# A change to a kernel

A Trainium2 kernel in Tile. Each change is traced through the code before it is run; then its result is given, and at the end why.

## The reference

~~~python
import jax, jax.numpy as jnp
from jax import lax
import numpy as np
D_MODEL = 1024
BATCH = 1
SEQ = 2048
DEPTH = 1
GRID_W = 64
N_HEADS = 8
N_KV_HEADS = 2
HEAD_DIM = 64
GQA_GROUP = N_HEADS // N_KV_HEADS
ATTN_WIDTH = N_HEADS * HEAD_DIM
KV_WIDTH = N_KV_HEADS * HEAD_DIM
LRU_WIDTH = D_MODEL - ATTN_WIDTH
LRU_BLOCKS = 8
LRU_BLOCK = LRU_WIDTH // LRU_BLOCKS
LRU_C = 8.0
LRU_CONV_W = 4
D_FF = 3 * D_MODEL
FFN_CONV_W = 3
Q_BLOCK = 128
ROPE_THETA = 10000.0
EPS = 1e-6
IN_WIDTH = ATTN_WIDTH + 2 * KV_WIDTH + 2 * LRU_WIDTH
kernel_name = "hymba_attn_rglru_convffn_encoder"
def rms_norm(x, g):
    xf = x.astype(jnp.float32)
    y = xf * lax.rsqrt(jnp.mean(xf * xf, axis=-1, keepdims=True) + EPS)
    return (y * g.astype(jnp.float32)).astype(x.dtype)
def depthwise_conv(x, w, b, left, right):
    y = lax.conv_general_dilated(
        x, w[:, None, :].astype(x.dtype), window_strides=(1,), padding=[(left, right)],
        dimension_numbers=("NWC", "WIO", "NWC"), feature_group_count=x.shape[-1])
    return y + b.astype(x.dtype)
def rope_1d(x, pos):
    d = x.shape[-1]
    inv_freq = 1.0 / (ROPE_THETA ** (jnp.arange(0, d, 2, dtype=jnp.float32) / d))
    ang = pos.astype(jnp.float32)[:, None] * inv_freq[None, :]
    cos = jnp.cos(ang)[None, :, None, :]
    sin = jnp.sin(ang)[None, :, None, :]
    xf = x.astype(jnp.float32)
    x1, x2 = xf[..., : d // 2], xf[..., d // 2:]
    return jnp.concatenate([x1 * cos - x2 * sin, x2 * cos + x1 * sin], axis=-1).astype(x.dtype)
def axial_rope(x, row, col):
    half = x.shape[-1] // 2
    return jnp.concatenate([rope_1d(x[..., :half], row), rope_1d(x[..., half:], col)], axis=-1)
def block_attention(q, k, v):
    B, S = q.shape[0], q.shape[1]
    nb = S // Q_BLOCK
    qg = q.reshape(B, nb, Q_BLOCK, N_KV_HEADS, GQA_GROUP, HEAD_DIM).transpose(1, 0, 2, 3, 4, 5)
    def one_block(qb):
        s = jnp.einsum("bqkgd,bskd->bkgqs", qb, k).astype(jnp.float32)
        p = jax.nn.softmax(s, axis=-1).astype(v.dtype)
        return jnp.einsum("bkgqs,bskd->bqkgd", p, v)
    o = lax.map(one_block, qg)
    return o.transpose(1, 0, 2, 3, 4, 5).reshape(B, S, ATTN_WIDTH)
def _linear_combine(left, right):
    a1, b1 = left
    a2, b2 = right
    return a1 * a2, a2 * b1 + b2
def rg_lru(xc, wa, ba, wx, bx, lam, reverse):
    B, S, _ = xc.shape
    xf = xc.astype(jnp.float32)
    xb = xf.reshape(B, S, LRU_BLOCKS, LRU_BLOCK)
    r = jax.nn.sigmoid(jnp.einsum("bshi,hij->bshj", xb, wa.astype(jnp.float32)) + ba.astype(jnp.float32))
    i = jax.nn.sigmoid(jnp.einsum("bshi,hij->bshj", xb, wx.astype(jnp.float32)) + bx.astype(jnp.float32))
    r = r.reshape(B, S, LRU_WIDTH)
    i = i.reshape(B, S, LRU_WIDTH)
    log_a = LRU_C * r * jax.nn.log_sigmoid(lam.astype(jnp.float32))
    a = jnp.exp(log_a)
    mult = jnp.sqrt(-jnp.expm1(2.0 * log_a))
    start = S - 1 if reverse else 0
    mult = jnp.where((jnp.arange(S) == start)[None, :, None], 1.0, mult)
    b = mult * i * xf
    _, h = lax.associative_scan(_linear_combine, (a, b), reverse=reverse, axis=1)
    return h
def setup_inputs(seed: int = 0) -> dict:
    key = jax.random.key(seed)
    ks = jax.random.split(key, 32)
    f32 = jnp.float32
    def nrm(k, shape, scale):
        return jax.random.normal(k, shape, f32) * scale
    def gain(k, shape):
        return 1.0 + 0.02 * jax.random.normal(k, shape, f32)
    def lam_init(k):
        u = jax.random.uniform(k, (DEPTH, LRU_WIDTH), f32, 0.9, 0.999)
        a = u ** (1.0 / LRU_C)
        return jnp.log(a) - jnp.log1p(-a)
    L = DEPTH
    return {
        "x": jax.random.normal(ks[0], (BATCH, SEQ, D_MODEL), f32),
        "norm1_g": gain(ks[1], (L, D_MODEL)),
        "w_in": nrm(ks[2], (L, D_MODEL, IN_WIDTH), D_MODEL ** -0.5),
        "q_norm_g": gain(ks[3], (L, HEAD_DIM)),
        "k_norm_g": gain(ks[4], (L, HEAD_DIM)),
        "lru_conv_w": nrm(ks[5], (L, LRU_CONV_W, LRU_WIDTH), LRU_CONV_W ** -0.5),
        "lru_conv_b": nrm(ks[6], (L, LRU_WIDTH), 0.01),
        "wa_f": nrm(ks[7], (L, LRU_BLOCKS, LRU_BLOCK, LRU_BLOCK), LRU_BLOCK ** -0.5),
        "ba_f": nrm(ks[8], (L, LRU_BLOCKS, LRU_BLOCK), 0.01),
        "wx_f": nrm(ks[9], (L, LRU_BLOCKS, LRU_BLOCK, LRU_BLOCK), LRU_BLOCK ** -0.5),
        "bx_f": nrm(ks[10], (L, LRU_BLOCKS, LRU_BLOCK), 0.01),
        "lam_f": lam_init(ks[11]),
        "wa_b": nrm(ks[12], (L, LRU_BLOCKS, LRU_BLOCK, LRU_BLOCK), LRU_BLOCK ** -0.5),
        "ba_b": nrm(ks[13], (L, LRU_BLOCKS, LRU_BLOCK), 0.01),
        "wx_b": nrm(ks[14], (L, LRU_BLOCKS, LRU_BLOCK, LRU_BLOCK), LRU_BLOCK ** -0.5),
        "bx_b": nrm(ks[15], (L, LRU_BLOCKS, LRU_BLOCK), 0.01),
        "lam_b": lam_init(ks[16]),
        "w_out": nrm(ks[17], (L, D_MODEL, D_MODEL), D_MODEL ** -0.5),
        "norm2_g": gain(ks[18], (L, D_MODEL)),
        "w_up": nrm(ks[19], (L, D_MODEL, 2 * D_FF), D_MODEL ** -0.5),
        "up_conv_w": nrm(ks[20], (L, FFN_CONV_W, 2 * D_FF), FFN_CONV_W ** -0.5),
        "up_conv_b": nrm(ks[21], (L, 2 * D_FF), 0.01),
        "w_down": nrm(ks[22], (L, D_FF, D_MODEL), D_FF ** -0.5),
        "final_g": gain(ks[23], (D_MODEL,)),
    }
def reference(x, norm1_g, w_in, q_norm_g, k_norm_g, lru_conv_w, lru_conv_b,
              wa_f, ba_f, wx_f, bx_f, lam_f, wa_b, ba_b, wx_b, bx_b, lam_b,
              w_out, norm2_g, w_up, up_conv_w, up_conv_b, w_down, final_g):
    B, S, _ = x.shape
    rows = S // GRID_W
    row = jnp.repeat(jnp.arange(rows, dtype=jnp.int32), GRID_W)
    col = jnp.tile(jnp.arange(GRID_W, dtype=jnp.int32), rows)
    splits = [ATTN_WIDTH, ATTN_WIDTH + KV_WIDTH, ATTN_WIDTH + 2 * KV_WIDTH,
              ATTN_WIDTH + 2 * KV_WIDTH + LRU_WIDTH]
    for l in range(DEPTH):
        h = rms_norm(x, norm1_g[l])
        z = h @ w_in[l]
        q, k, v, xr, yr = jnp.split(z, splits, axis=-1)
        q = rms_norm(q.reshape(B, S, N_HEADS, HEAD_DIM), q_norm_g[l])
        k = rms_norm(k.reshape(B, S, N_KV_HEADS, HEAD_DIM), k_norm_g[l])
        q = axial_rope(q, row, col) * (HEAD_DIM ** -0.5)
        k = axial_rope(k, row, col)
        v = v.reshape(B, S, N_KV_HEADS, HEAD_DIM)
        attn_out = block_attention(q, k, v)
        xc = depthwise_conv(xr, lru_conv_w[l], lru_conv_b[l], 2, 1)
        h_fwd = rg_lru(xc, wa_f[l], ba_f[l], wx_f[l], bx_f[l], lam_f[l], False)
        h_bwd = rg_lru(xc, wa_b[l], ba_b[l], wx_b[l], bx_b[l], lam_b[l], True)
        lru_out = ((h_fwd + h_bwd) * jax.nn.gelu(yr.astype(jnp.float32))).astype(x.dtype)
        mixed = jnp.concatenate([attn_out, lru_out], axis=-1) @ w_out[l]
        x = x + mixed
        h = rms_norm(x, norm2_g[l])
        u = depthwise_conv(h @ w_up[l], up_conv_w[l], up_conv_b[l], 1, 1)
        gate, val = jnp.split(u, 2, axis=-1)
        x = x + (jax.nn.gelu(gate) * val) @ w_down[l]
    return rms_norm(x, final_g)
_drawn_inputs = setup_inputs
def setup_inputs(seed=0):
    import zlib
    import numpy as np
    out = dict(_drawn_inputs(seed))
    spreads = {}
    factors = {'norm1_g': 4.126,
     'q_norm_g': 8.0,
     'k_norm_g': 8.0,
     'ba_f': 43.027,
     'bx_f': 40.27,
     'ba_b': 47.772,
     'bx_b': 43.629,
     'norm2_g': 11.763,
     'up_conv_b': 22.38,
     'final_g': 8.447}
    for name, (base, spread) in spreads.items():
        noise = np.random.default_rng([zlib.crc32(name.encode()), seed]).standard_normal(out[name].shape)
        drawn = base * np.exp(spread * noise) if base else spread * noise
        out[name] = __import__('jax').numpy.asarray(drawn.astype(out[name].dtype))
    for name, factor in factors.items():
        out[name] = (out[name] * factor).astype(out[name].dtype)
    return out
~~~

## The kernel

This version passes the check below. Parts that the changes do not touch are left out, as marked.

~~~python
import math
from contextlib import ExitStack
import numpy as np
import concourse.bass as bass
import concourse.tile as tile
from concourse import mybir
from concourse._compat import with_exitstack
F32 = mybir.dt.float32
F32R = mybir.dt.float32r
BF16 = mybir.dt.bfloat16
I32 = mybir.dt.int32
AF = mybir.ActivationFunctionType
ALU = mybir.AluOpType
AX = mybir.AxisListType
PSUM = bass.MemoryType.PSUM
DRAM = bass.MemoryType.DRAM
S = 2048
D = 1024
KT = 8
# ... lines 20 to 23 left out
CT = 4
FT = 24
# ... lines 26 to 31 left out
def advance(g, n):
    for _ in range(n):
        next(g, None)
def tail_part(g, n):
    for _ in range(n):
        next(g, None)
        yield
def chain(*gens):
    for g in gens:
        yield from g
def run_all(*streams):
    live = [[g, 0, n] for g, n in streams if g is not None]
    while live:
        live.sort(key=lambda s: (s[1] + 1) / s[2])
        s = live[0]
        try:
            next(s[0])
            s[1] += 1
        except StopIteration:
            live.remove(s)
# ... lines 52 to 59 left out
    for _ in main:
        pass
@with_exitstack
def block_kernel(ctx, tc, x, g1, wqkv, wxy, qkg, rope, cw, cb, wg, bg, lam, w_out, g2,
                 w_up, ucw, ucb, w_down, gf, ident, out):
    nc = tc.nc
    ACT, DVE, POOL, PE, SP = nc.scalar, nc.vector, nc.gpsimd, nc.tensor, nc.sync
    def dma(out, in_, eng=SP):
        eng.dma_start(out=raw_bits(out), in_=raw_bits(in_))
    const = ctx.enter_context(tc.tile_pool(name="const", bufs=1))
    dram = ctx.enter_context(tc.tile_pool(name="dram", bufs=1, space=DRAM))
# ... lines 71 to 81 left out
    g_d = [dram.tile([128, S], F32, name=f"g_d{f}") for f in range(FT)]
# ... lines 83 to 89 left out
        for _ in range(3):
            newton(v, y, t)
        return y
    def inv_sqrt(pool, ss, n, scale, tag):
        v = pool.tile([128, n], F32, tag=f"{tag}v", name=f"{tag}v")
        y = pool.tile([128, n], F32, tag=f"{tag}y", name=f"{tag}y")
        t = pool.tile([128, n], F32, tag=f"{tag}t", name=f"{tag}t")
        ACT.activation(out=y, in_=ss, func=AF.Sqrt, scale=scale, bias=eps_s)
        DVE.tensor_scalar(v, ss, scale, EPS, ALU.mult, ALU.add)
        DVE.reciprocal(out=y, in_=y)
        newton(v, y, t)
        return y
    def newton(v, y, t):
        DVE.tensor_tensor(out=t, in0=y, in1=y, op=ALU.mult)
        DVE.scalar_tensor_tensor(out=t, in0=t, scalar=-0.5, in1=v, op0=ALU.mult, op1=ALU.mult)
        DVE.scalar_tensor_tensor(out=y, in0=t, scalar=1.5, in1=y, op0=ALU.add, op1=ALU.mult)
    def split(hi, lo, src, e_hi, e_lo):
        if e_hi is ACT:
            ACT.activation(out=hi, in_=src, func=AF.Copy)
        elif e_hi is POOL:
            POOL.tensor_scalar(hi, src, 1.0, 1.0, ALU.mult, ALU.mult)
        else:
            DVE.tensor_copy(hi, src)
        e_lo.tensor_tensor(out=lo, in0=src, in1=f32(hi), op=ALU.subtract)
# ... lines 114 to 127 left out
    with tc.manual_schedule():
# ... lines 129 to 133 left out
        def opener(stack, side="left"):
            def pool(name, bufs, **kw):
                return stack.enter_context(tc.tile_pool(name=name, bufs=bufs, side=side, **kw))
            return pool
# ... lines 138 to 140 left out
        xp = pool("xp", 4)
# ... lines 142 to 150 left out
        rawp = pool("b_raw", 2)
        phy = ExitStack()
        wyp = opener(phy, "right")("b_wy", 1)
        xt, hT = {}, {}
# ... lines 155 to 160 left out
        def inv_rms0():
            for r in range(4):
                y = rstd1[:, r:r + 1]
                ss = t2p.tile([128, 2], F32, tag="ss", name="ss")
# ... lines 165 to 169 left out
        def prep(b, first, eng):
            for r0 in (0, 2):
                if first:
                    ss = t2p.tile([128, 2], F32, tag="ss", name="ss")
# ... lines 174 to 186 left out
        def trans(b, after, on_dve=()):
# ... lines 188 to 260 left out
        def lru_conv(s, e, b, ct):
# ... lines 262 to 264 left out
            src = lambda j: xr[b, ct][:, o + j - 2:o + j - 2 + n]
# ... lines 266 to 343 left out
        def lru_of(b):
            todo = [(s, e, {}) for s, e in pieces[b]]
            while todo:
                s, e, xcs = todo.pop(0)
                ahead = None
                if todo:
                    s2, e2, xcs2 = todo[0]
# ... lines 351 to 353 left out
        phx = ExitStack()
# ... lines 355 to 359 left out
        def load_w(ct):
            wp = wxp if ct < CT else wyp
            if ct in (2, 3):
                raw = [gyp.tile([128, 512], F32, tag="gy", name="raw").rearrange("p (a b) -> p a b", b=128)
                       for _ in range(2)]
                for j in range(2):
                    dma(out=raw[j], in_=wxy[ct][:, j * 4:j * 4 + 4, :])
            else:
                t = rawp.tile([128, KT, 128], F32, tag="raw", name="raw")
                dma(out=t, in_=wxy[ct])
                raw = [t[:, 0:4], t[:, 4:8]]
            hi = wp.tile([128, KT, 128], F32R, name=f"wx_hi{ct}")
            lo = wp.tile([128, KT, 128], F32R, name=f"wx_lo{ct}")
            wx[ct] = hi, lo
            return raw
        def split_w(ct, raw, e_hi=POOL, e_lo=POOL):
# ... lines 376 to 440 left out
        raw = [load_w(0)]
        dma(out=idn, in_=ident)
        dma(out=g1_s, in_=g1)
        raw += [load_w(ct) for ct in (1, 2, 3)]
        for t, src in ((cw_s, cw), (cb_s, cb), (lam_s, lam), (bg_s, bg), (g2_s, g2)):
# ... lines 446 to 462 left out
        raws = []
        more = iter([(slice(k, k + 2), slice(0, 512)) for k in range(0, KT, 2)]
                    + [(slice(k, k + 4), slice(512, 768)) for k in range(0, KT, 4)])
        def load_raw():
            cut = next(more, None)
            if cut:
                w = cut[1].stop - cut[1].start
                raws.append(rawp.tile([128, 1024 // w, w], F32, tag="raw", name="raw"))
# ... lines 471 to 492 left out
        with ExitStack() as ph:
            pool = opener(ph)
            wp = pool("a_w", 1)
            s1 = pool("a_s1", 1)
            sp_ = pool("a_s", 2)
# ... lines 498 to 524 left out
            def kv_proj(b, tg=None):
# ... lines 526 to 529 left out
                def mm(r, k):
# ... lines 531 to 533 left out
                    for n, (lh, rh) in enumerate(((hi, wk_hi), (hi, wk_lo), (lo, wk_hi))):
                        PE.matmul(ps[r], lhsT=lh[:, r * 128:(r + 1) * 128], rhs=rh[:, k, :],
                                  start=k == 0 and n == 0, stop=k == KT - 1 and n == 2)
                def done(r):
                    sq = s1.tile([128, 128], F32, tag="sqk", name="sq")
# ... lines 539 to 544 left out
                    DVE.tensor_tensor(out=vhl[:, r, :, 0:64], in0=vps, in1=f32(vhl[:, r, :, 64:128]), op=ALU.subtract)
                    if r == 3:
                        dma(out=v_d[b], in_=vhl)
                        zk_t[b, "y"] = inv_sqrt(sp_, ssk, 8, 1.0 / HD, "r8")
                yield from products(4, mm, done, tg)
            def to_dram(zs, d, pp=None, tp=None, via=False, fp=None):
                if tp is None:
# ... lines 552 to 554 left out
                t = (pp or sp_).tile([128, 2, 512], F32R, tag="plo" if pp else "t", name="t")
                if via:
                    f = fp or sp_.tile([128, 512], F32, tag="sq", name="tf")
                    ACT.activation(out=f, in_=tp, func=AF.Copy)
                    ACT.activation(out=t[:, 0], in_=f, func=AF.Copy)
                    POOL.tensor_tensor(out=t[:, 1], in0=f, in1=f32(t[:, 0]), op=ALU.subtract)
                else:
                    split(t[:, 0], t[:, 1], tp, ACT, DVE)
                dma(out=d.rearrange("e p q -> p e q"), in_=t)
            def k_rope(b, tab):
# ... lines 565 to 567 left out
                t2 = sp_.tile([128, 4, KV, HD], F32, tag="sq", name="t2")
# ... lines 569 to 580 left out
            def q_proj(b, tg=None):
                ssq = sp_.tile([128, 32], F32, tag="ssq", name="ssq")
                zq_t[b] = []
                ps = {}
                def mm(r, k):
# ... lines 586 to 588 left out
                    for n, (lh, rh) in enumerate(((hi, wq_hi), (hi, wq_lo), (lo, wq_hi))):
                        PE.matmul(ps[r], lhsT=lh[:, r * 128:(r + 1) * 128], rhs=rh[:, k, :],
                                  start=k == 0 and n == 0, stop=k == KT - 1 and n == 2)
                def done(r):
                    sq = sp_.tile([128, 512], F32, tag="sq", name="sq")
# ... lines 594 to 598 left out
                    zq_t[b].append(z)
                    if r % 2:
                        zq_t[b, r // 2] = (rsqrt if b == 3 else inv_sqrt)(sp_, ssq[:, r * 8 - 8:r * 8 + 8], 16, 1.0 / HD, "r16")
                yield from products(4, mm, done, tg)
            def q_post(b, tab):
                for r0 in (0, 2):
                    y = zq_t[b, r0 // 2].rearrange("p (r h o) -> p r h o", r=2, o=1)
                    zs = [zq_t[b][r].rearrange("p (h d) -> p h d", d=HD) for r in (r0, r0 + 1)]
                    t2 = [sp_.tile([128, 8, HD], F32, tag="sq", name="t2") for _ in range(2)]
                    e1 = e2 = (POOL, POOL if (b, r0) == (0, 2) else DVE)
                    for i, z in enumerate(zs):
                        e1[i].tensor_tensor(out=z, in0=z, in1=y[:, i].to_broadcast([128, 8, HD]), op=ALU.mult)
                    for i, e in enumerate(e2):
# ... lines 612 to 615 left out
                    for i, z in enumerate(zs):
# ... lines 617 to 626 left out
            def idle(n):
                for _ in range(n):
# ... lines 629 to 637 left out
            ps_k = None
# ... lines 639 to 643 left out
            phr.close()
            rpool = opener(phk, "right")
            kvp = rpool("c_kv", 1)
            kc_ = rpool("c_k", 1)
            qp = rpool("c_q", 3)
            zps.append(opener(phz, "right")("a_z2", 4))
            phq = ExitStack()
            ps_k = opener(phq, "right")("a_pk", 2, space=PSUM)
            hpx.append(opener(phh)("a_hx", 1))
# ... lines 653 to 713 left out
            for b in (2, 1):
                weave(q_proj(b, trans(b, b - 1)), 16,
                      (chain(k_rope(b + 1, tabs[b + 1]), k_out(b + 1), q_post(b + 1, tabs[b + 1])), 4, 0, 16))
# ... lines 717 to 720 left out
            phq.close()
            ps_mx = opener(phk, "right")("c_pmx", 1, space=PSUM)
            ps_k = None
            load_q(0)
            load_q(1)
            weave(kv_proj(0, trans(0, None)), 16,
                  (chain(k_rope(1, tabs[1]), k_out(1), q_post(1, tabs[1])), 4, 0, 12))
# ... lines 728 to 730 left out
            weave(q_proj(0), 16, (k_rope(0, tabs[0]), 1, 0, 1), (chain(k_out(0), load_k(0), q_out(1)), 6, 3, 8),
                  (pre, 4, 2, 6), (pre, 4, 9, 16), (post, 1, 10, 11))
            advance(post, 1)
            max_row(0)
            run_all((pre, 4))
            phh.close()
        phx.close()
        ph1.close()
        phw = ExitStack()
        pool = opener(phw)
# ... lines 741 to 744 left out
        wo_hi = wop.tile([128, KT, D], F32R, name="wo_hi")
        wo_lo = wop.tile([128, KT, D], F32R, name="wo_lo")
        stb = wop.tile([128, CT], F32, name="stb")
        def split_wo():
            for k in range(KT):
                raw = lp.tile([128, D], F32, tag="l", name="raw")
                dma(out=raw, in_=w_out[:, k, :])
                yield
                ACT.activation(out=wo_hi[:, k, :], in_=raw, func=AF.Copy)
                yield
                for j in range(4):
                    cols = slice(j * 256, j * 256 + 256)
                    POOL.tensor_tensor(out=wo_lo[:, k, cols], in0=raw[:, cols], in1=f32(wo_hi[:, k, cols]),
                                       op=ALU.subtract)
# ... lines 759 to 763 left out
        def mix_parts(v):
            cols = slice(v * 256, (v + 1) * 256)
            def load(ct):
                t = lp.tile([128, 4, 256], F32, tag="l", name="l")
                dma(out=t, in_=lru_d[ct][:, :, cols])
                return t
            def parts(pool, src, t):
                m = mix_tile(pool, t)
                hi, lo = m[:, 0:256], m[:, 256:512]
                split(hi, lo, src, ACT, DVE)
                return hi, lo
            ld = [load(0), load(1)]
            c, half = divmod(v, 2)
            early = ops_[-1] is not lp
            if early:
# ... lines 779 to 791 left out
            for ct in (0, 1):
                lru_part(ct)
                ld.append(load(ct + 2))
                yield
            if not early:
# ... lines 797 to 805 left out
            if early:
# ... lines 807 to 810 left out
        with ExitStack() as ph:
            pool = opener(ph)
# ... lines 813 to 817 left out
            ps_ab = pool("c_pab", 1, space=PSUM)
            ps_s = pool("c_ps", 2, space=PSUM)
# ... lines 820 to 831 left out
            def prob(m):
                if m >= 8 * NU:
                    return
                ps = sps.pop(m)
# ... lines 836 to 840 left out
            def prob_lo(m):
                p, p_hi = pfs.pop(m)
                p_lo = plp.tile([128, 2, 512], F32R, tag="plo", name="plo")
                DVE.tensor_tensor(out=p_lo, in0=p, in1=f32(p_hi), op=ALU.subtract)
# ... lines 845 to 853 left out
            def pv_lo(m):
                u, i = divmod(m, 8)
                p_hi, p_lo = probs.pop(m)
# ... lines 857 to 863 left out
            def finish(u):
# ... lines 865 to 870 left out
                else:
                    pool = fp if half else fp2
                    e = pool.tile([128, 512], F32, tag=f"a{half}", name="fa")
                    z = pool.tile([128, 512], F32, tag=f"b{half}", name="fb")
                ACT.activation(out=e, in_=pa.pop(u), func=AF.Copy)
                yield
                ACT.activation(out=z[0:65], in_=pb.pop(u), func=AF.Copy)
# ... lines 878 to 888 left out
                e0, y, z0 = parts.pop((c, p))
# ... lines 890 to 916 left out
            def attention():
# ... lines 918 to 921 left out
                for m in range(8 * NU):
# ... lines 923 to 934 left out
                    for g in ends:
                        next(g, None)
                    if m in LATE:
                        next(late)
                    if m == LATE[-1] + 1:
                        phz.close()
                        fp2 = opener(phk, "right")("c_f2", 2)
# ... lines 942 to 956 left out
                pv_lo(m - 1)
                for g in ends:
                    yield from g
                yield from finish(NU - 1)
            att = attention()
            advance(att, 40)
            run_all((split_wo(), 48), (tail_part(att, 212), 212))
            run_all((att, 10), (mix_parts(2 * NB - 1), 7))
        phk.close()
        phb, pht, phs, phf = ExitStack(), ExitStack(), ExitStack(), ExitStack()
        pool = opener(phb)
        ops_.append(pool("d_o", 1))
        mlps[0] = pool("d_ml0", 1)
# ... lines 970 to 976 stand in the diff
        phx = ExitStack()
        axp = opener(phx, "right")("e_ax", 1)
        rpool = opener(pht, "right")
        xp = rpool("d_x", 5)
        hs = rpool("d_hs", 4)
# ... lines 982 to 988 stand in the diff
                dma(out=xt[n], in_=x[n * 128:(n + 1) * 128, :])
        def emit_out(v):
            ss = sp_.tile([128, 2], F32, tag="ss", name="ss")
            x1t[v] = []
            for r in range(2):
                n0 = 2 * v + 1 - r
                rows = slice((1 - r) * 128, (2 - r) * 128)
                ps = [ps_m.tile([128, 512], F32, tag="po", name="po") for _ in range(2)]
                x1 = xt.pop(n0)
                for i in range(2):
                    n = 0
                    for k in (4, 5, 6, 7, 0, 1, 2, 3):
                        hi, lo = mix[v, k]
                        for lh, rh in ((hi, wo_hi), (hi, wo_lo), (lo, wo_hi)):
                            PE.matmul(ps[i], lhsT=lh[:, rows], rhs=rh[:, k, i * 512:(i + 1) * 512],
                                      start=n == 0, stop=n == 23)
                            n += 1
                        if k % 2:
                            yield
                    cols = slice(i * 512, i * 512 + 512)
                    DVE.tensor_tensor(out=x1[:, cols], in0=ps[i], in1=x1[:, cols], op=ALU.add)
                junk = sp_.tile([128, D], BF16, tag="junk", name="junk")
                ACT.activation(out=junk, in_=x1, func=AF.Square, accum_out=ss[:, r:r + 1])
# ... lines 1012 to 1018 stand in the diff
            w = 3
            a, y, b, rr = (hs.tile([128, 512], F32, tag="st", name="fl") for _ in range(4))
            sc = sp_.tile([128, 8], F32, tag="sc", name="sc")
            dma(out=sc, in_=sig_d[w].rearrange("h (p q) -> (h p) q", q=8))
            for half in range(2):
                rows = slice(half * 64, half * 64 + 64)
                for i, t in enumerate((a, y, b)):
                    dma(out=t[rows], in_=last_d[half, i * 64:i * 64 + 64])
            yield
            DVE.reciprocal(out=sc, in_=sc)
            POOL.tensor_tensor(out=a, in0=a, in1=y, op=ALU.add)
            POOL.tensor_tensor(out=a, in0=a, in1=b, op=ALU.add)
            yield
# ... lines 1032 to 1035 left out
            yield
            POOL.tensor_tensor(out=a, in0=a, in1=rr, op=ALU.mult)
            yield
            dma(out=o_d[0][3], in_=a)
        def emit_h2(v):
            src = x1t.pop(v)
            for k0 in range(0, KT, 2):
                tp = ps_t[-1].tile([128, 2, 256], F32, tag="tp", name="tp")
                for j in range(2):
                    for r in range(2):
                        PE.transpose(tp[:, j, (1 - r) * 128:(2 - r) * 128],
                                     src[r][:, (k0 + j) * 128:(k0 + j + 1) * 128], idn)
                t = hs.tile([128, 2, 256], F32, tag="st", name="st")
                ACT.activation(out=t[:, 0], in_=tp[:, 0], func=AF.Copy, scale=g2_s[:, k0:k0 + 1])
# ... lines 1050 to 1061 stand in the diff
                raw = rawp.tile([128, KT, 128], F32, tag="raw", name="raw")
# ... lines 1063 to 1102 stand in the diff
            yield s2, POOL
            POOL.tensor_tensor(out=a21, in0=a11, in1=a21, op=ALU.subtract)
# ... lines 1105 to 1130 stand in the diff
                next(last, None)
            h2_ = emit_h2(v + 1) if v + 1 < NV else iter(())
            advance(nxt, 1)
            advance(out_, 2)
# ... lines 1135 to 1146 stand in the diff
            else:
                nxt = iter(())
# ... lines 1149 to 1171 stand in the diff
            for n, (lh, rh) in enumerate(((whi, hi), (whi, lo), (wlo, hi))):
                PE.matmul(ps, lhsT=lh, rhs=rh, start=start and n == 0, stop=stop and n == 2, skip_group_check=more)
# ... lines 1174 to 1218 stand in the diff
        def copy(out, ps):
            ACT.activation(out=out, in_=ps, func=AF.Copy)
# ... lines 1221 to 1256 stand in the diff
            load_w(i + 2)
            b = {}
            for slot, j in enumerate((0, 1, 2, 3, 4, 5, 6)):
                own = {4: 0, 5: 3, 6: 2}.get(j, j)
                ps = b[j] = bank(own) if own == j else b[own]
# ... lines 1262 to 1354 stand in the diff
                    t = x1s[c, r] = xp.tile([128, D], F32, tag="x", name="x1_t")
                    dma(out=t, in_=x1_d[c][r])
            def down(n, r):
                c, f = units[n]
                if f == 0:
                    po[r] = [ps_d.tile([128, 512], F32, tag=f"o{r}{j}", name="po") for j in range(2)]
                g, w = gw[n]
                rows = slice(r * 128, (r + 1) * 128)
                for j in range(2):
                    cols = slice(j * 512, (j + 1) * 512)
                    for m, (a, b) in enumerate(((0, 0), (0, 1), (1, 0))):
                        PE.matmul(po[r][j], lhsT=g[:, a, rows], rhs=w[:, b, cols], start=f == 0 and m == 0,
                                  stop=f == FT - 1 and m == 2)
            def finish_rows(c, r):
                d = x1s.pop((c, r))
                end = (c, r) == (0, 3)
                s2 = se.tile([128, 2], F32, tag="s2", name="s2")
                junk = se.tile([128, D], BF16, tag="junk", name="junk")
                for j in range(2):
                    cols = slice(j * 512, (j + 1) * 512)
                    DVE.tensor_tensor(out=d[:, cols], in0=po[r][j], in1=d[:, cols], op=ALU.add)
                    if end:
                        ACT.activation(out=junk[:, cols], in_=d[:, cols], func=AF.Square, accum_out=s2[:, j:j + 1])
                if end:
                    DVE.tensor_tensor(out=s2[:, 0:1], in0=s2[:, 0:1], in1=s2[:, 1:2], op=ALU.add)
                else:
                    ACT.activation(out=junk, in_=d, func=AF.Square, accum_out=s2[:, 0:1])
                y = se.tile([128, 1], F32, tag="r1", name="r1")
                ACT.activation(out=y, in_=s2[:, 0:1], func=AF.Sqrt, scale=1.0 / D, bias=eps_s)
                yield
                DVE.reciprocal(out=y, in_=y)
                n = 2 if end else 1
                for j in range(n):
                    cols = slice(j * D // n, (j + 1) * D // n)
                    DVE.scalar_tensor_tensor(out=d[:, cols], in0=d[:, cols], scalar=y, in1=gf_s[:, cols],
# ... lines 1390 to 1396 stand in the diff
                c = units[n0][0]
                for r in range(4):
                    for n in range(n0, n0 + HELD):
                        down(n, r)
                    if r < HELD:
                        prep(n0 + HELD + r)
                for n in range(n0 + HELD, n0 + FT - HELD):
                    prep(n + HELD)
                    for r in range(4):
                        down(n, r)
                    if n == n0 + 8:
                        load_x1(c)
                for r in range(4):
                    for n in range(n0 + FT - HELD, n0 + FT):
                        down(n, r)
                    if r < HELD:
                        prep(n0 + FT + r)
                    now = finish_rows(c, r)
                    next(now)
                    for _ in last:
                        pass
                    last = now
            for _ in last:
                pass
# ... lines 1421 to 1428 left out
def kernel(**inputs):
# ... lines 1430 to 1435 left out
    heads = lambda m: m.reshape(D, -1, HD)[:, :, perm].reshape(D, -1)
    ktile = lambda m: m.reshape(KT, 128, -1).transpose(1, 0, 2)
    col = lambda v, n: v.reshape(n, 128).T
    wqkv = ktile(np.concatenate([heads(w[:, :AW]), heads(w[:, AW:AW + KW]), w[:, AW + KW:AW + 2 * KW]], 1))
    wxy = w[:, AW + 2 * KW:].reshape(KT, 128, 2 * CT, 128).transpose(2, 1, 0, 3)
    wg = np.zeros((128, 4, CT, 128), np.float32)
    bg = np.zeros((128, 4, CT), np.float32)
    for g, (m, bias) in enumerate((("wa_f", "ba_f"), ("wx_f", "bx_f"), ("wa_b", "ba_b"), ("wx_b", "bx_b"))):
        for ct in range(CT):
            for hh in range(2):
                rows = slice(hh * 64, hh * 64 + 64)
                wg[rows, g, ct, rows] = a[m][0, 2 * ct + hh]
        bg[:, g, :] = a[bias][0].reshape(CT, 128).T
    arrays = {
        "x": a["x"][0],
        "g1": col(a["norm1_g"][0], KT),
# ... lines 1452 to 1461 left out
        "g2": col(a["norm2_g"][0], KT),
        "w_up": a["w_up"][0].reshape(KT, 128, 2 * FT, 128).transpose(2, 1, 0, 3),
        "ucw": a["up_conv_w"][0].reshape(3, 2 * FT, 128).transpose(2, 1, 0),
        "ucb": col(a["up_conv_b"][0], 2 * FT),
        "w_down": a["w_down"][0].reshape(FT, 128, D),
        "gf": a["final_g"].reshape(1, D),
# ... lines 1468 to 1471 left out
    for name, v in arrays.items():
        v = np.ascontiguousarray(v)
        feed[f"in_{name}"] = v
        args.append(nc.dram_tensor(f"in_{name}", v.shape, mybir.dt.from_np(v.dtype), kind="ExternalInput").ap())
    args.append(nc.dram_tensor("out_0", (S, D), F32, kind="ExternalOutput").ap())
# ... lines 1477 to 1479 left out
    return r.results[0]["out_0"].reshape(1, S, D)
~~~

## The check

Each version is built for the chip and then run in the instruction-level simulator with its race detector on. The run must end, and the outputs must be finite and agree with the reference within bounds. A version can fail by a data race, a semaphore race, a deadlock, NaN or inf, wrong values, a read of memory that it has not written, or a refusal by the build. The simulator fills memory that was never written with NaN and refuses most reads of bytes that still belong to an earlier tile. Tile gives a tile its slot at its first write; tiles of one tag take their slots in the order in which the code first writes them, while other ready work may be reordered; a deadlock over slots is found when the kernel is built. The race detector takes semaphore waits and drains, with what follows from them, as order. Queue order serves between TensorE's matmuls and transposes, except in the row-tile case below; on another engine it does not order a compute instruction's write after an earlier compute instruction's read, whatever the distance. It also counts as data races, when nothing orders them, two engines on one PSUM bank and 32-partition quadrant, reads included; two matmuls from different row tiles of one tiling mode into one bank and quadrant; and two Pool instructions in which different Q7 cores both read or both write the same 16 partitions, the cores being counted from each operand's start partition. A wait on an engine's compute instruction covers its earlier compute instructions. Most reads of SBUF or PSUM bytes last written under another tensor's name are refused, padding included.

## Change 1, to the kernel above

~~~diff
--- before.py
+++ after.py
@@ -970,7 +970,7 @@
         mps[0] = pool("d_m0", 1)
         ps_m = pool("d_pm", 4, space=PSUM)
         rpool = opener(phf, "right")
-        fkp = {0: rpool("e_f0", 1)}
+        fkp = [rpool("e_f0", 1)]
         tbp = [rpool("e_b", 1)]
         tap = rpool("e_s", 1)
         rawp = rpool("e_raw", 3)
@@ -982,7 +982,7 @@
         sp_ = rpool("d_s", 2)
         ps_t = [opener(phs, "right")("d_pt", 4, space=PSUM)]
         NV = 2 * NB
-        xt, x1t = {}, {}
+        xt, x1t, sums = {}, {}, {}
         def load_x(n):
             if n >= 0:
                 xt[n] = xp.tile([128, D], F32, tag="x", name="x_t")
@@ -1012,7 +1012,11 @@
                 dma(out=x1_d[n0 // 4][n0 % 4], in_=x1, eng=ACT)
                 x1t[v].append(x1)
                 yield
-            y = inv_sqrt(sp_, ss, 2, 1.0 / D, "r2")
+            sums[v] = ss
+            if v:
+                scale_rows(v)
+        def scale_rows(v):
+            y = inv_sqrt(sp_, sums.pop(v), 2, 1.0 / D, "r2")
             for r in range(2):
                 ACT.activation(out=x1t[v][r], in_=x1t[v][r], func=AF.Copy, scale=y[:, r:r + 1])
         def finish_last():
@@ -1050,12 +1054,12 @@
                 DVE.tensor_scalar(t[:, 1], tp[:, 1], g2_s[:, k0 + 1:k0 + 2], None, ALU.mult)
                 dma(out=h2_d[v // 2][:, k0:k0 + 2, v % 2 * 256:v % 2 * 256 + 256], in_=t)
                 yield
-        steps = [(h, f) for h in (1, 0) for f in range(FT)]
-        raws, fa, fb = {}, {}, {}
+        steps = [(1, f) for f in range(FT)] + [(0, f) for f in range(FT - 1, -1, -1)]
+        raws, fa, fb, got = {}, {}, {}, {}
         def flat(t):
             return t.rearrange("p a b -> p (a b)")
         def load_w(i):
-            if i >= len(steps):
+            if i >= len(steps) or i == FT:
                 return
             raws[i] = []
             for t in (steps[i][1], FT + steps[i][1]):
@@ -1063,40 +1067,43 @@
                 dma(out=raw, in_=w_up[t])
                 raws[i].append(flat(raw))
         def load_b(h, k):
-            pool = tbp[k % len(tbp)]
-            got = []
+            got[h, k] = []
             for kk in (k, k + 4):
                 for c in (2 * h, 2 * h + 1):
-                    t = pool.tile([128, 512], F32, tag=f"b{len(got)}", name="b")
+                    t = tbp[SETS[h][k]].tile([128, 512], F32, tag=f"b{len(got[h, k])}", name="b")
                     dma(out=t, in_=h2_d[c][:, kk, :])
-                    got.append(t)
-            return got
-        def b_forms(h, k, got=None):
-            b11, b12, b21, b22 = got or load_b(h, k)
-            yield
+                    got[h, k].append(t)
+        ORDER = (0, 5, 2, 4, 3, 1, 6)
+        SETS = {1: (0, 0, 1, 0), 0: (0, 1, 0, 1)}
+        def b_forms(h, k):
+            b11, b12, b21, b22 = got.pop((h, k))
             t3 = tbp[0].tile([128, 512], F32, tag="t3", name="t3")
             def form(j, src, e_lo):
-                t = fkp[min(k, 1)].tile([128, 2, 512], F32R, tag=f"f{j}{k}", name="fb")
+                t = fkp[k].tile([128, 2, 512], F32R, tag=f"f{j}{k}", name="fb")
                 split(t[:, 0], t[:, 1], src, ACT, e_lo)
                 fb[j, k] = t
+            DVE.tensor_tensor(out=t3, in0=b22, in1=b12, op=ALU.subtract)
             form(0, b11, DVE)
-            POOL.tensor_tensor(out=t3, in0=b22, in1=b12, op=ALU.subtract)
-            form(5, b22, DVE)
+            yield
+            POOL.tensor_tensor(out=b12, in0=b12, in1=b11, op=ALU.subtract)
+            form(5, b22, POOL)
+            yield
             form(2, t3, DVE)
-            POOL.tensor_tensor(out=b12, in0=b12, in1=b11, op=ALU.subtract)
+            yield
+            DVE.tensor_tensor(out=b11, in0=t3, in1=b11, op=ALU.add)
             form(4, b21, POOL)
             yield
-            DVE.tensor_tensor(out=b22, in0=t3, in1=b11, op=ALU.add)
-            form(1, b22, DVE)
             form(3, b12, DVE)
             yield
-            DVE.tensor_tensor(out=b21, in0=b21, in1=b22, op=ALU.subtract)
+            DVE.tensor_tensor(out=b21, in0=b21, in1=b11, op=ALU.subtract)
+            form(1, b11, DVE)
+            yield
             form(6, b21, POOL)
             yield
-        def a_tmp(i, keep=False):
+        def a_srcs(i):
             g, v = raws.pop(i)
             a11, a12, a21, a22 = g[:, 0:512], g[:, 512:1024], v[:, 0:512], v[:, 512:1024]
-            s1, s2 = (tap.tile([128, 512], F32, tag=f"s{n}", name="s") for n in range(2))
+            s1, s2, s4 = (tap.tile([128, 512], F32, tag=f"s{n}", name="s") for n in (1, 2, 4))
             POOL.tensor_tensor(out=s1, in0=a21, in1=a22, op=ALU.add)
             yield a11, DVE
             POOL.tensor_tensor(out=s2, in0=s1, in1=a11, op=ALU.subtract)
@@ -1105,26 +1112,32 @@
             yield a21, DVE
             yield s1, POOL
             yield a12, DVE
-            s4 = tbp[0].tile([128, 512], F32, tag="t3", name="s4") if keep else a12
             POOL.tensor_tensor(out=s4, in0=a12, in1=s2, op=ALU.subtract)
             yield s4, DVE
             yield a22, POOL
         first = []
         def a_first():
-            for j, (src, e_lo) in enumerate(a_tmp(0, True)):
+            for j, (src, e_lo) in enumerate(a_srcs(0)):
                 t = axp.tile([128, 2, 128], F32R, tag=f"x{j}", name="ax")
                 split(t[:, 0], t[:, 1], src[:, 0:128], ACT, e_lo)
                 first.append((src, e_lo, t))
+                yield
         for n in (15, 14):
             load_x(n)
         nxt = mix_parts(NV - 2)
         next(nxt)
+        more = iter(())
         for v in range(NV - 1, -1, -1):
             out_ = emit_out(v)
             if v == NV - 2:
                 last = finish_last()
             advance(nxt, 1)
             advance(out_, 1)
+            if v == 3:
+                more = b_forms(1, 0)
+            if v == 2:
+                more = a_first()
+            advance(more, 2)
             advance(nxt, 1)
             run_all((tail_part(nxt, 4), 4), (tail_part(out_, 6), 6))
             if v < NV - 1:
@@ -1135,12 +1148,15 @@
             advance(nxt, 1)
             advance(out_, 1)
             advance(h2_, 2)
+            advance(more, 2)
             advance(out_, 1)
             if v < NV - 1:
                 next(last, None)
             load_x(2 * v - 1)
             advance(h2_, 2)
-            advance(out_, 5)
+            advance(out_, 2)
+            advance(more, 4)
+            advance(out_, 3)
             nxt = mix_parts(v - 2) if v > 1 else None
             if nxt:
                 next(nxt)
@@ -1149,23 +1165,22 @@
             for _ in out_:
                 pass
             load_x(2 * v - 2)
-            if v == 2:
-                run_all((b_forms(1, 0), 4))
+            if v == 4:
+                load_b(1, 0)
                 load_w(0)
-            if v == 1:
-                a_first()
+            if v == 3:
+                load_b(1, 1)
         phs.close()
         phb.close()
+        phw.close()
         phu = ExitStack()
         pool = opener(phu)
-        ps_k = pool("e_pk", 1, space=PSUM)
+        ps_k = opener(phf)("e_pk", 1, space=PSUM)
         ps_t.append(opener(pht, "right")("e_pt", 1, space=PSUM))
         banks = {}
         def bank(j):
             banks[j] = ps_k.tile([128, 512], F32, tag=f"b{j}", name="pu")
             return banks[j]
-        for j in (4, 5, 6, 0, 1, 2, 3):
-            bank(j)
         def mms(i, j, k, ps, start, stop, more=False):
             whi, wlo = fa[i][j](k)
             hi, lo = fb[j, k][:, 0], fb[j, k][:, 1]
@@ -1174,45 +1189,66 @@
         def cut(t):
             return lambda k: (t[:, 0, k * 128:k * 128 + 128], t[:, 1, k * 128:k * 128 + 128])
         def by_tile(i, k):
-            if k == 0 and i:
-                for j in range(7):
+            for j in ORDER:
+                if k == 0:
                     bank(j)
-            for j in range(7):
                 mms(i, j, k, banks[j], k == 0, k == 3)
+                yield j
+        def run(g):
+            for _ in g:
+                pass
         fa[0] = [cut(t) for _, _, t in first]
-        by_tile(0, 0)
-        for _ in emit_h2(0):
+        run(by_tile(0, 0))
+        fkp.append(pool("e_f1", 1))
+        for _ in b_forms(1, 1):
             pass
-        pht.close()
-        phw.close()
-        pool = opener(phu)
-        fkp[1] = pool("e_f1", 1)
         ap = pool("e_a", 9)
-        yp = pool("e_y", 1)
-        cp = pool("e_c", 1)
-        yg, yv = (yp.tile([128, D + 4], F32, name=f"y{t}") for t in range(2))
-        ug, uv = (yp.tile([128, D + 1], F32, name=f"u{t}") for t in range(2))
-        p1, u2, xs = (yp.tile([128, 512], F32, name=f"p{t}") for t in range(3))
-        ucw_s = cp.tile([128, 2 * FT, 3], F32, name="ucw_s")
-        ucb_s = cp.tile([128, 2 * FT], F32, name="ucb_s")
-        sv = cp.tile([128, FT, 2, 2], F32, name="sv")
-        dma(out=ucw_s, in_=ucw)
-        dma(out=ucb_s, in_=ucb)
         for j, (src, e_lo, _) in enumerate(first):
             t = ap.tile([128, 2, 512], F32R, tag="a", name="fa")
             split(t[:, 0, 128:512], t[:, 1, 128:512], src[:, 128:512], ACT, e_lo)
             fa[0][j] = cut(t)
+        scale_rows(0)
+        tbp.append(pool("e_b2", 1))
+        load_b(1, 2)
+        load_b(1, 3)
+        fkp.append(pool("e_f2", 1))
+        h2_ = emit_h2(0)
+        for n, j in enumerate(by_tile(0, 1)):
+            if n > 2:
+                next(h2_)
+        pht.close()
+        phx.close()
+        fkp.append(pool("e_f3", 1))
+        rpool = opener(phy := ExitStack(), "right")
+        yp = rpool("e_y", 1)
+        cp = rpool("e_c", 1)
+        yg, yv = (yp.tile([128, D + 4], F32, name=f"y{t}") for t in range(2))
+        ug, uv = (yp.tile([128, D + 1], F32, name=f"u{t}") for t in range(2))
+        u2 = yp.tile([128, 512], F32, name="u2")
+        ucw_s = cp.tile([128, 2 * FT, 3], F32, name="ucw_s")
+        ucb_s = cp.tile([128, 2 * FT], F32, name="ucb_s")
+        sv = cp.tile([128, FT, 2, 2], F32, name="sv")
+        load_w(1)
+        dma(out=ucw_s, in_=ucw)
+        dma(out=ucb_s, in_=ucb)
         for t in (yg, yv):
             POOL.memset(t[:, 0:1], 0.0)
             POOL.memset(t[:, D + 1:D + 4], 0.0)
         def a_forms(i):
             if i >= len(steps):
                 return
+            if i == FT:
+                fa[i] = fa[i - 1]
+                return
             fa[i] = []
-            for src, e_lo in a_tmp(i):
+            srcs = a_srcs(i)
+            now = next(srcs)
+            while now:
+                then = next(srcs, None)
                 t = ap.tile([128, 2, 512], F32R, tag="a", name="fa")
-                split(t[:, 0], t[:, 1], src, ACT, e_lo)
+                split(t[:, 0], t[:, 1], now[0], ACT, now[1])
                 fa[i].append(cut(t))
+                now = then
                 yield
         def add(out, a, ps):
             DVE.tensor_tensor(out=out, in0=ps, in1=a, op=ALU.add)
@@ -1221,36 +1257,52 @@
         g1c, g2c, v1c, v2c = (t[:, o:o + 512] for t in (yg, yv) for o in (1, 513))
         def out_by_tile():
             b = dict(banks)
-            copy(p1, b[0])
-            add(u2, p1, b[1])
-            add(xs, u2, b[2])
-            add(v2c, xs, b[3])
+            copy(u2, b[0])
+            copy(g1c, b[0])
+            yield
+            yield
+            yield
+            add(g1c, g1c, b[4])
+            yield
+            yield
+            add(u2, u2, b[1])
+            add(v2c, u2, b[2])
+            add(v1c, u2, b[2])
+            add(v2c, v2c, b[3])
             add(g2c, u2, b[3])
             yield
             add(g2c, g2c, b[5])
-            add(g1c, p1, b[4])
-            add(v1c, xs, b[6])
+            add(v1c, v1c, b[6])
             yield
         def conv(i):
             h, f = steps[i]
             w = D if h else D + 1
-            for t, y in enumerate((yg, yv)):
+            def taps(t, y, u, o):
+                DVE.scalar_tensor_tensor(out=u[:, 0:w], in0=y[:, o:o + w], scalar=ucw_s[:, t * FT + f, o:o + 1],
+                                         in1=u[:, 0:w], op0=ALU.mult, op1=ALU.add)
+            def middle(t, y, u):
+                ch = t * FT + f
                 if h:
                     ACT.activation(out=sv[:, f, t, :], in_=y[:, 1:3], func=AF.Copy)
                 else:
                     ACT.activation(out=y[:, D + 1:D + 3], in_=sv[:, f, t, :], func=AF.Copy)
-            for t, (y, u) in enumerate(((yg, ug), (yv, uv))):
-                ch = t * FT + f
                 ACT.activation(out=u[:, 0:w], in_=y[:, 1:1 + w], func=AF.Identity, scale=ucw_s[:, ch, 1:2],
                                bias=ucb_s[:, ch:ch + 1])
-                for o in (0, 2):
-                    DVE.scalar_tensor_tensor(out=u[:, 0:w], in0=y[:, o:o + w], scalar=ucw_s[:, ch, o:o + 1],
-                                             in1=u[:, 0:w], op0=ALU.mult, op1=ALU.add)
-                if t == 0:
-                    ACT.activation(out=u[:, 0:w], in_=u[:, 0:w], func=AF.Gelu_apprx_tanh)
-                yield
+            middle(1, yv, uv)
+            yield
+            taps(1, yv, uv, 0)
+            taps(1, yv, uv, 2)
+            yield
+            middle(0, yg, ug)
+            taps(0, yg, ug, 0)
+            yield
+            taps(0, yg, ug, 2)
+            yield
+            ACT.activation(out=ug[:, 0:w], in_=ug[:, 0:w], func=AF.Gelu_apprx_tanh)
+            yield
             DVE.tensor_tensor(out=ug[:, 0:w], in0=ug[:, 0:w], in1=uv[:, 0:w], op=ALU.mult)
-            dma(out=g_d[f][:, 1025 * h:1025 * h + (w - h)], in_=ug[:, h:w])
+            yield
+            dma(out=g_d[f][:, 1025 * h:1025 * h + (w - h)], in_=ug[:, h:w], eng=ACT)
             yield
         def step(i, before):
             nxt = a_forms(i + 1)
@@ -1262,93 +1314,88 @@
                 for k in range(4):
                     mms(i, j, k, ps, own == j and k == 0, own == j and k == 3, own != j)
                 if slot == 1:
-                    copy(p1, b[0])
+                    copy(u2, b[0])
                 if slot == 2:
-                    add(u2, p1, b[1])
+                    add(u2, u2, b[1])
+                next(before, None)
                 if slot == 3:
-                    add(xs, u2, b[2])
+                    add(v2c, u2, b[2])
                 if slot == 4:
-                    add(v2c, xs, b[3])
+                    add(v2c, v2c, b[3])
                 if slot == 5:
                     copy(g1c, b[0])
                 if slot == 6:
                     add(g2c, u2, b[3])
-                next(before, None)
                 next(nxt, None)
-            for _ in before:
-                pass
+            run(before)
             def rest():
                 add(v1c, u2, b[2])
                 yield from conv(i)
             return rest()
         def step_by_tile(i, before, made, rows=None):
             nxt = a_forms(i + 1)
-            got = {}
-            if rows is not None:
-                got = {k: load_b(rows, k) for k in range(2)}
             for k in range(made, 4):
-                by_tile(i, k)
-                next(before, None)
-                if k < made + 2:
-                    next(nxt, None)
-                if rows is not None:
-                    for _ in b_forms(rows, k, got[k]):
+                forms = b_forms(rows, k) if rows is not None else iter(())
+                if k == 3:
+                    run(before)
+                    run(nxt)
+                    out = None
+                for j in by_tile(i, k):
+                    if k == 3:
+                        out = out or out_by_tile()
+                        next(out)
+                    elif j % 2:
                         next(before, None)
-                    if k < 2:
-                        got[k + 2] = load_b(rows, k + 2)
-                else:
-                    next(before, None)
-            for g in (before, nxt):
-                for _ in g:
-                    pass
+                        next(nxt, None)
+                    next(forms, None)
+                run(forms)
+                if rows is not None and k < 2:
+                    load_b(rows, k + 2)
+            run(out)
             load_w(i + 2)
-            left = chain(out_by_tile(), conv(i))
-            next(left)
-            return left
-        load_w(1)
-        for k in (1, 2, 3):
-            for _ in b_forms(1, k):
-                pass
-        left = step_by_tile(0, iter(()), 1)
-        phx.close()
-        tbp.append(opener(phf, "right")("e_b2", 1))
+            return conv(i)
+        for k in (2, 3):
+            run(b_forms(1, k))
+        left = step_by_tile(0, iter(()), 2)
         for i in range(1, len(steps)):
+            if i == FT - 2:
+                load_b(0, 0)
+                load_b(0, 1)
             if i == FT - 1:
                 left = step_by_tile(i, left, 0, 0)
-            elif i == len(steps) - 1:
-                left = step_by_tile(i, left, 0)
             else:
                 left = step(i, left)
-        for _ in left:
-            pass
         phu.close()
-        phf.close()
         with ExitStack() as ph:
             pool = opener(ph)
+            gp = pool("f_g", 6)
+            wp = pool("f_w", 6)
             grp = pool("f_gr", 3)
             wrp = pool("f_wr", 3)
-            gp = pool("f_g", 6)
-            wp = pool("f_w", 6)
-            xp = pool("f_x", 6)
-            se = pool("f_s", 2)
-            cp = pool("f_c", 1)
-            ps_d = pool("f_pd", 1, space=PSUM)
-            gf_s = cp.tile([128, D], F32, name="gf_s")
             units = [(c, f) for c in range(NB - 1, -1, -1) for f in range(FT)]
-            gw, x1s, po = {}, {}, {}
+            gw, x1s, po, rw = {}, {}, {}, {}
             HELD = 3
+            def load(n, early=False):
+                c, f = units[n]
+                if early:
+                    wraw = flat(rawp.tile([128, KT, 128], F32, tag="raw", name="wraw"))
+                    graw = tbp[0].tile([128, 512], F32, tag=f"b{n}", name="graw")
+                else:
+                    wraw = wrp.tile([128, D], F32, tag="w", name="wraw")
+                    graw = grp.tile([128, 512], F32, tag="g", name="graw")
+                dma(out=wraw, in_=w_down[f])
+                dma(out=graw, in_=g_d[f][:, c * 512:(c + 1) * 512])
+                rw[n] = wraw, graw
             def prep(n):
                 if n >= len(units):
                     return
-                c, f = units[n]
-                graw = grp.tile([128, 512], F32, tag="g", name="graw")
-                wraw = wrp.tile([128, D], F32, tag="w", name="wraw")
-                dma(out=wraw, in_=w_down[f])
-                dma(out=graw, in_=g_d[f][:, c * 512:(c + 1) * 512])
+                if n not in rw:
+                    load(n)
+                wraw, graw = rw.pop(n)
                 g = gp.tile([128, 2, 512], F32R, tag="g", name="dg")
                 w = wp.tile([128, 2, D], F32R, tag="w", name="dw")
+                split(g[:, 0], g[:, 1], graw, ACT, POOL)
                 split(w[:, 0], w[:, 1], wraw, ACT, DVE)
-                split(g[:, 0], g[:, 1], graw, ACT, POOL)
                 gw[n] = g, w
             def load_x1(c):
                 for r in range(4):
@@ -1390,7 +1437,18 @@
                                              op0=ALU.mult, op1=ALU.mult)
                     dma(out=out[c * 512 + r * 128:c * 512 + (r + 1) * 128, cols], in_=d[:, cols])
             for n in range(HELD):
+                load(n, True)
+            for n in range(HELD):
                 prep(n)
+                next(left)
+            run(left)
+            phy.close()
+            phf.close()
+            xp = pool("f_x", 6)
+            se = pool("f_s", 2)
+            cp = pool("f_c", 1)
+            ps_d = pool("f_pd", 1, space=PSUM)
+            gf_s = cp.tile([128, D], F32, name="gf_s")
             dma(out=gf_s, in_=gf.to_broadcast([128, D]))
             last = iter(())
             for n0 in range(0, len(units), FT):
~~~

### Trace

1. The hunks, in order.
 - `fkp` becomes a list, `fkp[k]` serves each k, and pools `e_f1`, `e_f2`, `e_f3` are appended later.
 - `sums` is added. `emit_out` stores `ss` and calls `scale_rows(v)` only when `v` is nonzero.
 - `steps` runs its second half backwards, and `load_w(FT)` returns early.
 - `load_b` fills `got[h, k]` using `SETS`. `b_forms` pops that entry, and its operations are reordered.
 - `a_srcs` gets its own tag `s4`. `a_first` becomes a generator.
 - The v loop interleaves `more`. `load_b(1, 0)` and `load_w(0)` run when v is 4, and `load_b(1, 1)` runs when v is 3.
 - `phw` closes early, `ps_k` moves to `phf`, and `h2(0)` is emitted inside `by_tile(0, 1)`.
 - `out_by_tile`, `conv`, `step` and `step_by_tile` are re-timed, and `p1` and `xs` go away.
 - The final phase opens `f_g`, `f_w`, `f_gr` and `f_wr` first, loads three units through `rawp` and `tbp[0]`, then closes `phy` and `phf`.

2. Deferred scaling. For v = 0, `sums[0] = ss` is kept and `scale_rows(0)` runs before `h2_ = emit_h2(0)` takes its first step. `sp_` and `hs` belong to `pht`, closed only after that. For v = 7..1 the scaling ends `emit_out(v)`, which `for _ in out_` drains before the next iteration starts `emit_h2(v)`. The x1 rows go to `x1_d` before the in-place scale, as before. This closes.

3. Generator counts for `more`. `b_forms` has 7 yields: after form 0, 5, 2, 4, 3, 1 and 6. Iteration v = 3 advances it by 2 + 2 + 4 = 8, so it ends there. Is the single-slot `b0..b3` of `tbp[0]` reused too soon by `load_b(1, 1)`? That load is written at the end of v = 3, after all reads of the earlier tiles, so the slots can be released. `a_first` has 7 yields against 8 advances in v = 2, giving 7 entries in `first`. Both close.

4. Who writes the bytes that `load_b(1, 0)` reads? Its lines are `for c in (2 * h, 2 * h + 1)` and `dma(out=t, in_=h2_d[c][:, kk, :])`. With h = 1, c is 2 and 3, and kk is 0 and 4, over all 512 columns. The writer is `dma(out=h2_d[v // 2][:, k0:k0 + 2, v % 2 * 256:v % 2 * 256 + 256], in_=t)` in `emit_h2`. Hence `h2_d[3]` needs `emit_h2(7)` and `emit_h2(6)`, while `h2_d[2]` needs `emit_h2(5)` for columns 256:512 and `emit_h2(4)` for columns 0:256.

5. Loop trips. NV = 2 * NB = 8, because S = 2048 is four blocks of 512. The line is `h2_ = emit_h2(v + 1) if v + 1 < NV else iter(())`.
 - v = 7: an empty iterator.
 - v = 6: `emit_h2(7)` writes `h2_d[3]` columns 256:512.
 - v = 5: `emit_h2(6)` writes `h2_d[3]` columns 0:256.
 - v = 4: `emit_h2(5)` writes `h2_d[2]` columns 256:512. Then `if v == 4: load_b(1, 0)` reads `h2_d[2]` over all 512 columns, for kk 0 and 4.
 - v = 3: `emit_h2(4)` writes `h2_d[2]` columns 0:256, for the first time.
 So the load is written one iteration before half of its source exists.

6. Could anything write `h2_d[2]` columns 0:256 sooner? `emit_h2(4)` needs `x1t.pop(4)`, whose scaling happens only at the end of `emit_out(4)`, in iteration 4. The generator is created in iteration 3. The two `advance(h2_, 2)` calls per trip cover the four k0 values of one v, not more. Nothing printed writes those columns otherwise. The old code called `b_forms(1, 0)` at v = 2, after `emit_h2(4)` and `emit_h2(3)`, so its loads were safe.

7. Could Tile move the load behind the later write? Tile orders accesses by the program: the read comes first, so the later write in `emit_h2(4)` is held as a write after a read. The dependency enforces the wrong direction, and it is no data race. The DMA for kk = 0, c = 2 reads 128 partitions with 256 unwritten columns each, and kk = 4 does the same. Those tiles feed b11 and b21, which would enter forms 0, 4, 1, 3, 2-derived sums and so on if the run went on.

8. The second load, `load_b(1, 1)` at the end of v = 3, follows `emit_h2(4)`, so all of `h2_d[2]` and `h2_d[3]` is written. That one closes, which isolates the fault to k = 0.

9. Remaining places. PSUM: `ps_k` holds 7 tags of one bank and `e_pt` one bank, 8 in all. `phb` and `phs` close before these open, and `phf` as owner of `ps_k` closes before `f_pd` opens. Right-side order is `phf`, `phx`, `pht`, and closing `pht` then `phx` matches. `fkp` has index 1 when `b_forms(1, 1)` runs and index 3 before `b_forms(1, 3)`.

10. `out_by_tile` has 7 yields for the 7 values of `ORDER`. Bank 4 is read on the fourth call, after j = 4. Banks 1, 2 and 3 are read on the sixth, after j = 1. Bank 6 is read on the seventh, after j = 6. At i = FT - 1, `a_forms(FT)` reuses `fa[23]`, matching steps[24] = (0, 23), and `sv[:, 23]` is written by `conv(23)` before `conv(24)`. These agree.

11. Weighing. The read in steps 4 to 7 is certain on every schedule and comes before every later phase. It touches DRAM tile bytes that no instruction has written at that point. Were the read let through, NaN would follow, but the check counts the unwritten read itself first. The forecast is a failure as a read of never-written memory.

Verdict before the run: it reads memory that it has not written, or goes out of bounds (chance of passing: 4 in 100).

### Result

The version produced NaN or inf.

~~~text
NonfiniteError: h2_d2_91 has 32768 nan elements, 50%
~~~

## Trying a fix

Step 5 found it: `h2_d2_91` is `h2_d[2]`, and 32768 is 128 × 256, half of one 128 × 512 load. A repair must read after `emit_h2(4)`, so loads, forms and `a_first` each move one trip later, keeping the interleaving.

~~~diff
--- before.py
+++ after.py
@@ -1134,7 +1134,7 @@
             advance(nxt, 1)
             advance(out_, 1)
-            if v == 3:
+            if v == 2:
                 more = b_forms(1, 0)
-            if v == 2:
+            if v == 1:
                 more = a_first()
             advance(more, 2)
@@ -1166,8 +1166,8 @@
                 pass
             load_x(2 * v - 2)
-            if v == 4:
+            if v == 3:
                 load_b(1, 0)
                 load_w(0)
-            if v == 3:
+            if v == 2:
                 load_b(1, 1)
         phs.close()
~~~

By the end of trip v = 3 the four steps of `emit_h2(4)` have written the missing columns. Trips 2 and 1 each give eight advances for seven yields, so `b_forms(1, 0)` ends before `load_b(1, 1)` reuses its tags, and `first` is full before `by_tile(0, 0)`. No pool grows. The remaining risk is a second fault in the re-timed later steps that the early NaN hid; their bank and buffer orders agree on reading. Chance of passing: 85 in 100.

The patched version passed the check.

The pass confirms the order of load and writer, and no second fault showed; the patched version was not run on a chip. The patch cures the fault by moving the reads behind their writer. It gives up one trip of lead: the forms no longer interleave with v = 3, and `a_first` moves from v = 2 to v = 1. `load_w(0)` moved too, though it reads `w_up`, not `h2_d`; no run tested that move alone.

## Why change 1 failed

The deciding order comes from the code: a load placed before its writer in program order reads what stood there. That this shows as NaN comes from the stated fill of unwritten memory and the message. Before the change, `b_forms(1, 0)` at v = 2 did its own loading, two trips later than the failing load, and that protected the read.

By the code, a chip would also load bytes that the kernel had not yet written, and the products would rest on whatever stood there (not run).

The trace in hindsight. The cause was right, but the outcome named was not. Steps 4 to 6 decided it, and they hold.

Step 11 is false where it says "the check counts the unwritten read itself first": the check met NaN. Whether the unwritten DRAM read would be refused or show as NaN was a guess in that step.

The failing run did not test step 8's finding that `load_b(1, 1)` was safe in its old place, and the patched version moved that load. The trace named no second fault, and the patched version showed none.

To carry over. When a load is moved earlier in a software-pipelined loop, list for its trip which slices of the source the producer has already written, here `emit_h2(v + 1)` lagging `v` by one. Memory never written may be reported as NaN in the source tensor, not as a refused read.
